# A change to a kernel

A Trainium2 kernel in Tile. Each change is traced through the code before it is run; then its result is given, and at the end why.

## The inputs

From the reference program:

~~~python
D_MODEL = 1024
BATCH = 1
SEQ = 256
DEPTH = 2
GRID_W = 64
CTX_LEN = 256
N_MIXERS = 3
N_MOD = 9
FFN_HIDDEN = 256 * ((8 * D_MODEL + 767) // 768)
FFN_RESIDUAL = 0.5
DN_HEAD_DIM = 128
DN_HEADS = D_MODEL // DN_HEAD_DIM
DN_CONV = 5
DN_CHUNK = 64
SWA_HEAD_DIM = 64
SWA_HEADS = D_MODEL // SWA_HEAD_DIM
SWA_KV_HEADS = SWA_HEADS // 4
WINDOW = 128
ATTN_BLOCK = 128
RET_HEADS = 4
RET_QK_DIM = D_MODEL // RET_HEADS
RET_V_DIM = 2 * RET_QK_DIM
RET_CHUNK = 128
ROPE_BASE = 10000.0
EPS = 1e-6
D_RNN = 1024
RNN_BLOCKS = 16
RNN_BLOCK = D_RNN // RNN_BLOCKS
CONV_WIDTH = 4
LRU_C = 8.0
N_HEADS = 16
QK_NOPE = 64
QK_ROPE = 32
V_HEAD = 64
Q_LORA = 384
KV_LORA = 256
ROPE_THETA = 10000.0
Q_BLOCK = 128
D_MIX = N_HEADS * V_HEAD
IN_WIDTH = 2 * D_RNN + Q_LORA + KV_LORA + QK_ROPE + 2 * D_MIX
D_FF = 3 * D_MODEL
FFN_CONV_WIDTH = 3
ALPHA = (2 * DEPTH) ** 0.25
BETA = (8 * DEPTH) ** -0.25
NEG_INF = -1e30
_drawn_inputs = setup_inputs
def setup_inputs(seed=0):
    out = dict(first_inputs(seed))
    for name, value in second_inputs(seed + 1).items():
        if name != "x":
            out[name + "_2"] = value
    return out
def setup_inputs(seed=0):
    import zlib
    import numpy as np
    out = dict(_drawn_inputs(seed))
    spreads = {}
    factors = {'norm_g': 6.241,
     'dn_o_gain': 8.0,
     'swa_q_gain': 8.0,
     'swa_k_gain': 8.0,
     'swa_sink': 8.0,
     'conv_b_2': 4.044,
     'gx_b_2': 8.0,
     'ga_b_2': 8.0,
     'q_norm_g_2': 8.0,
     'kv_norm_g_2': 8.0,
     'ffn_conv_b_2': 6.07}
    for name, (base, spread) in spreads.items():
        noise = np.random.default_rng([zlib.crc32(name.encode()), seed]).standard_normal(out[name].shape)
        drawn = base * np.exp(spread * noise) if base else spread * noise
        out[name] = __import__('jax').numpy.asarray(drawn.astype(out[name].dtype))
    for name, factor in factors.items():
        out[name] = (out[name] * factor).astype(out[name].dtype)
    return out
~~~

## The kernel

This version passes the check below. Parts that the changes do not touch are left out, as marked.

~~~python
import math
from contextlib import ExitStack
import concourse.bass as bass
import concourse.tile as tile
from concourse import mybir
from concourse._compat import with_exitstack
F32 = mybir.dt.float32
F32R = mybir.dt.float32r
BF16 = mybir.dt.bfloat16
I32 = mybir.dt.int32
AF = mybir.ActivationFunctionType
ALU = mybir.AluOpType
AX = mybir.AxisListType
P = 128
# ... lines 15 to 17 left out
NJ = 22
DN_H = 8
def f(ap):
    return ap.bitcast(F32)
def const_table():
# ... lines 23 to 25 left out
    c = {}
    c["ident"] = (j == t)
    c["ones"] = np.ones((P, P))
    c["tri_f"] = (j <= t)
    c["tri_b"] = (j >= t)
# ... lines 31 to 41 stand in the diff
        if w < 32:
            r[b * 64 + w + 32, o] = -1.0
        else:
            r[b * 64 + w - 32, o] = 1.0
    c["rot64"] = r
# ... lines 47 to 58 left out
    cols = (tok % 64).astype(np.float32)
    ang = np.concatenate([rows[:, None] * inv[None, :], cols[:, None] * inv[None, :]], axis=1)
# ... lines 61 to 64 left out
    cols_, off, parts = {}, 0, []
    for k, v in c.items():
        v = np.asarray(v, dtype=np.float32)
        cols_[k] = (off, v.shape[1])
        off += v.shape[1]
        parts.append(v)
    return cols_, np.ascontiguousarray(np.concatenate(parts, axis=1))
def bf_table():
# ... lines 73 to 76 left out
    parts = [
# ... lines 78 to 81 left out
    return np.ascontiguousarray(np.concatenate([np.asarray(p, np.float32) for p in parts], axis=1)).astype(ml_dtypes.bfloat16)
CONST_COLS = const_table()[0]
# ... lines 84 to 87 left out
PAR_SPEC = [
    ("norm_g", 48), ("ada_b", 144), ("dn_conv", 120), ("dn_o_gain", 1), ("swa_q_gain", 1), ("swa_k_gain", 1),
    ("conv_w_2", 64), ("conv_b_2", 16), ("gx_b_2", 16), ("ga_b_2", 16), ("lru_lambda_2", 16),
    ("q_norm_g_2", 6), ("kv_norm_g_2", 4), ("ln1_g_2", 16), ("ln1_b_2", 16), ("ffn_conv_w_2", 288),
    ("ffn_conv_b_2", 96), ("ln2_g_2", 16), ("ln2_b_2", 16), ("cond", 16),
# ... lines 93 to 103 left out
def layouts(a):
# ... lines 105 to 112 left out
    par = {n: vec(np.asarray(a[n])) for n, _ in PAR_SPEC if n in a and n not in ("swa_q_gain", "swa_k_gain")}
    par.update(swa_q_gain=gq, swa_k_gain=gk, cond=cond)
    o["par"] = np.ascontiguousarray(np.concatenate([par[n] for n, _ in PAR_SPEC], axis=1))
    row = np.concatenate([a["dn_dt_bias"].reshape(-1), a["dn_a_log"].reshape(-1), a["swa_sink"].reshape(-1)])
# ... lines 117 to 160 left out
def weave(items, extra):
    out, at = [], 0
    for n, it in enumerate(items):
# ... lines 164 to 166 left out
        at = upto
# ... lines 168 to 177 left out
    for part, e in zip(DN_ORDER, extra):
# ... lines 179 to 205 left out
class Ker:
    def __init__(self, ctx, tc, I, out):
        self.tc, self.I, self.out = tc, I, out
# ... lines 209 to 220 left out
        self.threads, self.done = [], set()
        self.order, self.at, self.loaded = pieces(), 0, 0
        self.fed, self.solving = set(), 0
        self.dm, self.cv, self.ahead = [], [], NRAW - 2
    def note(self, eng, op, a, k):
# ... lines 226 to 231 left out
        cols = sum(1 for x in ins if math.prod(x.shape[1:]) == 1)
# ... lines 233 to 270 left out
    def need(self, *aps, b=0, p=0, s=0, when=None, e=None):
        return aps, b, p, s, when, e
    def free_of(self, kind):
        return self.pools[kind][1] - len(self.live[kind])
    def spawn(self, gen, prio):
        self.threads.append([prio, self.n, gen, self.need()])
        self.n += 1
        self.threads.sort(key=lambda t: t[:2])
    def run(self):
        while self.threads:
            best = None
            for th in self.threads:
                aps, b, p, s, when, e = th[3]
# ... lines 284 to 301 left out
    def get(self, kind, shape, dt=F32):
# ... lines 303 to 307 left out
    def free(self, *tiles):
        for t in tiles:
            for s in self.live.values():
                if t.tensor.name in s:
                    s.remove(t.tensor.name)
                    break
            else:
                raise AssertionError(t.tensor.name)
    def bank(self):
        return self.get("p", (P, 512))
    def blk(self, dt=F32, shape=(P, 512)):
        return self.get("b", shape, dt)
    def small(self, n=64):
        return self.get("s", (P, 64))[:, :n]
    def par(self, name, i=None, n=1):
        o, w = PAR_COLS[name]
        if i is None:
            return self.par_t[:, o:o + w]
        return self.par_t[:, o + i:o + i + n]
    def cload(self, t, names):
        cols = [CONST_COLS[n] for n in names]
        lo, hi = cols[0][0], cols[-1][0] + cols[-1][1]
        self.nc.sync.dma_start(t[:, :hi - lo], self.I["const"][:, lo:hi])
        return [t[:, o - lo:o - lo + w] for o, w in cols]
    def flex(self, n):
        now = self.clock["tensor"]
        d = max(now, self.clock["vector"]) + 65 + 1.04 * n
        g = max(now, self.clock["gpsimd"]) + 60 + 2.28 * n + (BIAS if self.solving else 0)
        return self.nc.vector if d <= g else self.nc.gpsimd
    def source(self, key):
        I, n = self.I, key[0]
        if n in ("ada", "w1"):
            return I[n][key[1], key[2], key[3]] if n == "w1" else I[n][key[1], key[2], key[3]], 1024
        if n == "w2":
            lo, hi = 1024 * key[4], min(1024 * key[4] + 1024, NJ * P)
# ... lines 343 to 357 left out
    def fill(self):
        while self.loaded < len(self.order) and self.free_of("r") and len(self.dm) < self.ahead:
# ... lines 360 to 363 left out
            if len(src.shape) == 3:
                dst = dst.rearrange("p (t c) -> p t c", t=src.shape[1])
            self.nc.sync.dma_start(dst, src)
            self.dm.append((key, t, n))
            self.loaded += 1
    def convert(self):
        while self.free_of("w"):
            e = next((e for e in self.dm if e[0][0] != "ada"), None)
            if e is None:
# ... lines 373 to 376 left out
            h, lo = w[:, 0], w[:, 1]
            self.nc.scalar.copy(h[:, :n], t[:, :n])
            self.flex(n).tensor_tensor(lo[:, :n], t[:, :n], f(h[:, :n]), ALU.subtract)
            self.free(t)
            self.cv.append((key, h, lo))
            self.fill()
    def modulation(self, until=None):
        while self.order[self.at][0] == "ada" and until not in self.fed:
            self.fill()
            k, t, _ = self.dm.pop(0)
            assert k == self.order[self.at], (k, self.order[self.at])
            self.at += 1
            yield self.need(t, p=1)
            self.ada(k[1], k[2], k[3], t)
    def pull(self, *key):
        yield from self.modulation()
        assert self.order[self.at] == key, (self.order[self.at], key)
        self.at += 1
        self.fill()
        self.convert()
        k, h, lo = self.cv.pop(0)
        assert k == key
        self.fill()
        yield self.need(lo)
        return h, lo
    def mm3(self, ps, wh, wl, xh, xl, start, stop):
        nc = self.nc
        nc.tensor.matmul(ps, wh, xh, start=start, stop=False)
        nc.tensor.matmul(ps, wh, xl, start=False, stop=False)
        nc.tensor.matmul(ps, wl, xh, start=False, stop=stop)
    def linear(self, ps, W, nk, X, first=0, total=None, off=0, done=True):
# ... lines 408 to 413 stand in the diff
        if done:
            self.free(W[0])
    def linear2(self, n, keys, X):
        W, B = [], []
        for key in keys:
            w = yield from self.pull(*key)
            W.append(w)
        yield self.need(p=2)
        B = [self.bank() for _ in keys]
        for k in range(8):
            xh, xl = X[k]
            w = slice(k * P, k * P + P)
            yield self.need(xl)
            for (wh, wl), ps in zip(W, B):
# ... lines 428 to 430 left out
        return B
    def tile_out(self, n, key, X):
        W = yield from self.pull(*key)
        yield self.need(p=1)
        ps = self.bank()
        yield from self.linear(ps[:, :n], W, len(X), X)
        return ps
    def split(self, y, h, lo):
        self.nc.scalar.copy(h, y)
# ... lines 440 to 445 stand in the diff
            return t[:, 0], t[:, 1]
        return self.blk(F32R), self.blk(F32R)
    def free_pairs(self, X):
        for h, l in X:
# ... lines 450 to 452 left out
    def setup(self):
        nc, I = self.nc, self.I
        keep = lambda n, shape, dt=F32: self.keep.tile(list(shape), dt, name=n)
# ... lines 456 to 460 left out
        nc.sync.dma_start(c0, I["par"][:, o:o + w])
        nc.vector.memset(self.cond, 0.0)
        nc.scalar.activation(self.cond[:, :, 0:2], c0.rearrange("p (k r) -> p k r", r=2), AF.Silu)
        for k in range(8):
            nc.sync.dma_start(self.x[k], I["xt"][:, k])
        self.ident, self.ones = self.cload(keep("io", (P, 256)), ["ident", "ones"])
        nc.sync.dma_start(self.par_t, I["par"])
# ... lines 468 to 470 left out
        self.row = keep("row", (P, 48))
        nc.sync.dma_start(self.row, I["row"])
        self.half = keep("half", (P, 8))
        nc.vector.memset(self.half, 0.5)
# ... lines 475 to 479 left out
        nc.vector.tensor_scalar(self.cw, self.par("dn_conv"), 0.5, None, ALU.mult)
        self.hgain = keep("hgain", (P, 1))
        nc.vector.tensor_scalar(self.hgain, self.par("dn_o_gain"), 0.5, None, ALU.mult)
        self.gq = keep("gq", (P, 1))
        nc.vector.tensor_scalar(self.gq, self.par("swa_q_gain"), 0.125, None, ALU.mult)
# ... lines 485 to 491 left out
    def c4(self, t):
        return t.rearrange("p (c n) -> p c n", n=P)
# ... lines 494 to 497 left out
        ps = self.aps
# ... lines 499 to 506 left out
    def ada_end(self, i, slot, ps):
        nc = self.nc
        yield self.need(b=1)
# ... lines 510 to 512 left out
        yield self.need(t, p=1)
        pt = self.bank()
# ... lines 515 to 531 left out
    def has(self, *keys):
        return lambda: all(k in self.done for k in keys)
    def stat(self, k, lo, hi):
# ... lines 535 to 539 left out
        elif k == 7:
            self.last = sq
        else:
            self.flex(n).tensor_tensor(self.acc[:, :n], self.acc[:, :n], sq[:, :n], ALU.add)
            self.free(sq)
    def norm(self, i, sub, segs):
        nc = self.nc
        lo, hi = segs[0][0], segs[-1][1]
        n = hi - lo
        nch = n // P
        yield self.need(self.acc, p=1)
        st = self.bank()
        for m, t in enumerate((self.acc, self.last)):
# ... lines 553 to 557 left out
        self.free(self.acc, self.last)
# ... lines 559 to 563 left out
        nc.vector.tensor_tensor(dg[:, :n].rearrange("p (c t) -> p c t", t=P),
                                self.ident.unsqueeze(1).to_broadcast([P, nch, P]),
                                r[:, 0:nch].unsqueeze(2).to_broadcast([P, nch, P]), ALU.mult)
        self.free(r)
        yield from self.modulation((i, 3 * sub + 1))
        yield self.need(dg, p=1, when=self.has(("ada", i, 3 * sub), ("ada", i, 3 * sub + 1)))
        bc = self.bank()
        nc.tensor.matmul(bc[:, :n], self.ones, dg[:, :n])
        self.free(dg)
        T, X = [], []
        for k in range(10):
            if k < 8:
                t = self.blk()
                nc.vector.tensor_tensor(t[:, :n], self.x[k][:, lo:hi], bc[:, :n], ALU.mult)
                for a, b, w in segs:
                    nc.scalar.activation(t[:, a - lo:b - lo], t[:, a - lo:b - lo], AF.Identity,
                                         scale=self.gs[i][sub][:, k, w:w + 1], bias=self.mod[i][3 * sub][:, k, w:w + 1])
                T.append((t, self.pair(n)))
                nc.scalar.copy(T[k][1][0], t[:, :n])
            if k >= 2:
                t, (h, l) = T[k - 2]
                self.flex(n).tensor_tensor(l, t[:, :n], f(h), ALU.subtract)
                self.free(t)
                X.append((h, l))
        self.free(bc)
        return X
    def residual(self, k, ps, i, slot, segs, nxt):
        lo = segs[0][0]
        for a, b, w in segs:
            self.nc.vector.scalar_tensor_tensor(self.x[k][:, a:b], ps[:, a - lo:b - lo],
                                                self.mod[i][slot][:, k, w:w + 1], self.x[k][:, a:b], ALU.mult, ALU.add)
        if nxt:
            self.stat(k, *nxt)
# ... lines 597 to 603 stand in the diff
            else:
                pp = []
# ... lines 606 to 619 stand in the diff
            for m in range(3):
                W = yield from self.pull("w2", i, which, k, m)
                if m == 0:
                    yield self.need(p=1)
                    ps = self.bank()
                yield from self.linear(ps[:, :n], W, min(8, NJ - 8 * m), G, 8 * m, NJ)
            yield self.need(when=self.has(("ada", i, slot)))
            self.residual(k, ps[:, :n], i, slot, segs, nxt)
            self.free(ps)
        self.free_pairs(G)
    def gates(self, ps):
        nc = self.nc
        abt = self.blk()
        nc.scalar.copy(abt[:32], ps[:32])
        self.free(ps)
        yield self.need(abt, p=1)
        pt = self.bank()
        for c in range(4):
            nc.tensor.transpose(pt[:, 32 * c:32 * c + 32], abt[:32, c * P:(c + 1) * P], self.ident[:32, :32])
        self.free(abt)
        ab = pt[:, :128].rearrange("p (c n) -> p c n", n=32)
        bc = lambda o: self.row[:, o:o + 8].unsqueeze(1).to_broadcast([P, 4, 8])
        pre, u, l, den, z2, na = (self.small() for _ in range(6))
        v4 = lambda t, d: t[:, 32 * d:32 * d + 32].rearrange("p (c h) -> p c h", h=8)
        self.G = {n: self.small() for n in ("beta", "g", "gcc", "e1", "e2", "al")}
        beta, g, gcc, e1, e2, al = (self.G[n] for n in ("beta", "g", "gcc", "e1", "e2", "al"))
        for d in range(2):
            nc.vector.tensor_tensor(v4(pre, d), ab[:, :, 16 * d:16 * d + 8], bc(8 * d), ALU.add)
            nc.scalar.activation(v4(beta, d), ab[:, :, 16 * d + 8:16 * d + 16], AF.Exp, scale=-1.0)
        self.free(pt)
# ... lines 650 to 653 left out
        for d in range(2):
            nc.vector.scalar_tensor_tensor(v4(g, d), v4(l, d), -1.0,
                                           na[:, 8 * d:8 * d + 8].unsqueeze(1).to_broadcast([P, 4, 8]), ALU.mult, ALU.mult)
        self.free(pre, u, l, den, z2, na)
        yield self.need(g, p=1)
# ... lines 659 to 669 left out
        self.done.add("gates")
    def softplus(self, pre, u, l, den, z2):
        nc = self.nc
        nc.vector.scalar_tensor_tensor(u, pre, -1.0, pre, ALU.mult, ALU.max)
        nc.scalar.activation(u, u, AF.Exp, scale=-1.0)
# ... lines 675 to 688 left out
    def dn_tile(self, t, ps, s, name):
        nc = self.nc
        yield self.need(ps, b=2, e="scalar")
        acc = self.blk()
        pv = ps.rearrange("p (s t) -> p s t", s=2)
        av = acc.rearrange("p (s t) -> p s t", s=2)
        tap = lambda d: self.cw[:, 24 * d + t:24 * d + t + 1]
        nc.scalar.activation(acc, ps, AF.Copy, scale=tap(2))
# ... lines 697 to 702 left out
        yield self.need(acc, b=1, e="scalar")
        th = self.blk()
        nc.scalar.activation(th, acc, AF.Tanh)
        yield self.need(th, e="vector")
# ... lines 707 to 709 left out
    def dn_first(self, h, s):
        nc = self.nc
        yield self.need(s=2, when=lambda: "kf" in s)
# ... lines 713 to 725 left out
        yield self.need(k, p=1)
        kt = turned(k)
        yield self.need(kt, b=2, e="scalar")
        squares(kt, ssk)
        yield self.need(kt, b=1, e="scalar")
# ... lines 731 to 733 left out
        yield self.need(k, p=1)
# ... lines 735 to 737 left out
        yield self.need(ssk, s=2, e="vector", when=self.has("gates"))
# ... lines 739 to 747 left out
        yield self.need(b=1)
        dg = s["dg"] = self.blk(F32, (P, 8, 32))
        DM = []
        for d in range(2):
# ... lines 752 to 757 left out
            nt = s["nt", d] = self.blk()
# ... lines 759 to 762 left out
            mask = self.bf("ge" if d == 0 else "le").unsqueeze(1).to_broadcast([P, 4, P])
            nc.vector.tensor_tensor(self.c4(dm), self.c4(gb), mask, ALU.add)
            yield self.need(dm, b=1, e="scalar")
            for c in range(4):
                nc.scalar.activation(self.ch(dm, c), self.ch(dm, c), AF.Exp, bias=self.gcol("gcc", d, c, h))
# ... lines 768 to 770 left out
            yield self.need(dm, nt)
            self.flex(512).tensor_tensor(nt, nt, dm, ALU.mult)
            yield self.need(nt, e="vector" if d == 0 else "scalar")
            for b in range(4):
                r = slice(32 * b, 32 * b + 32)
                src = self.c4(nt)[r, :, r]
# ... lines 777 to 779 left out
                else:
                    nc.scalar.copy(dst, src)
            DM.append(dm)
        self.free(kk)
        self.spawn(self.dn_solve(h, s), 1)
        yield self.need(when=lambda: "qf" in s)
        q = s["qf"]
        yield self.need(q, p=2)
# ... lines 788 to 792 left out
        yield self.need(qt, b=1, e="scalar")
# ... lines 794 to 800 left out
        for d in range(2):
            yield self.need(s["qg", d])
            self.flex(512).tensor_tensor(s["qg", d], q, s["qg", d], ALU.mult)
        self.free(q)
        yield self.need(when=lambda: "vf" in s)
        v = s["vf"]
        yield self.need(v, p=1)
        vt = turned(v)
        self.free(v)
        yield self.need(vt, nk, b=1, e="vector")
        s["v"] = self.blk()
        nc.vector.tensor_tensor(self.c4(s["v"]), self.c4(vt), nk.unsqueeze(2).to_broadcast([P, 4, P]), ALU.mult)
        self.free(vt, nk)
        self.done.add(("first", h))
    def dn_solve(self, h, s):
        nc = self.nc
        dg = s["dg"]
        yield self.need(dg, b=1, when=lambda: self.free_of("r") > 0)
# ... lines 819 to 821 left out
        tr = self.blk()
        t = tr[:32, :256]
        d1 = self.dr.tile([8, P, 32], F32, tag="d1", name=self.nm("d1"))
        nc.sync.dma_start(d1.rearrange("s p i -> p s i"), dg)
# ... lines 826 to 902 stand in the diff
        yield self.need(when=self.has(("first", h)))
        ps = yield from prod(tt, s["v"])
        yield self.need(ps, b=1, e="vector")
        u = s["u", d] = self.blk()
        nc.vector.tensor_tensor(c4(u), c4(ps), cc[:, 4 * d:4 * d + 4].unsqueeze(2).to_broadcast([P, 4, P]), ALU.mult)
        self.free(ps)
        yield self.need(b=1)
# ... lines 910 to 919 stand in the diff
        cc = s["c"]
        yield self.need(when=self.has(("inv", h, 0), ("inv", h, 1)))
        self.free(s["k"], s["v"])
        yield self.need(b=2, p=3, s=1)
# ... lines 924 to 967 left out
        on = V[0]
        nc.vector.tensor_tensor(self.c4(on), self.c4(o), rs.unsqueeze(2).to_broadcast([P, 4, P]), ALU.mult)
        self.free(o, V[1])
        yield self.need(on, p=1)
        ps = self.bank()
        for c in range(4):
            nc.tensor.transpose(self.ch(ps, c), self.ch(on, c), self.ident)
        nc.scalar.activation(on, ps, AF.Copy, scale=self.hgain)
        self.free(ps, s["c"], s["ss"], sso)
        self.OT[h] = on
        self.done.add(("ot", h))
        yield self.need(when=self.has(("z", h)))
        self.flex(512).tensor_tensor(on, on, self.Z[h], ALU.mult)
        self.free(self.Z[h])
        yield self.need(on, b=2, when=self.has("dnx"))
        self.Y[h] = self.pair(512)
        self.split(on, *self.Y[h])
        self.free(on)
        self.done.add(("y", h))
    def deltanet(self, X, i, segs, nxt):
        nc = self.nc
        away = self.dr.tile([P, 8, 512], F32, tag="away", name=self.nm("away"))
# ... lines 990 to 1004 stand in the diff
        self.spawn(self.gates(ps), 0)
        def heads(h):
            yield self.need(b=ROOM, s=2, when=self.has(("mz", h - FLIGHT)) if h >= FLIGHT else None)
            s = {"h": h}
            for name, t in (("kf", 8 + h), ("qf", h), ("vf", 16 + h)):
                ps = yield from self.tile_out(512, ("dn_in", 0, t), X)
                self.spawn(self.dn_tile(t, ps, s, name), 5)
                if name == "kf":
                    self.spawn(self.dn_first(h, s), 3)
        def silu(h, ps):
            yield self.need(ps, b=1, e="scalar")
            z = self.Z[h] = self.blk()
            nc.scalar.activation(z, ps, AF.Tanh, scale=0.5)
# ... lines 1018 to 1020 left out
            self.done.add(("z", h))
        def gate(h):
            yield self.need(b=6)
            ps = yield from self.tile_out(512, ("dn_in", 0, 24 + h), X)
            self.spawn(silu(h, ps), 5)
        for what, h in sum(DN_ORDER, []):
            yield from (heads(h) if what == "h" else gate(h))
        yield self.need()
        self.free_pairs(X)
        self.done.add("dnx")
        yield self.need(b=8 + 16)
        self.x = [self.blk() for _ in range(8)]
        for k in range(8):
            nc.sync.dma_start(self.x[k], away[:, k])
        for k in range(8):
            yield self.need(when=self.has(*[("y", h) for h in range(8)]))
            ps = yield from self.tile_out(512, ("dn_out", 0, k), self.Y)
# ... lines 1038 to 1044 stand in the diff
        cos, sin = self.cload(cs, ["swa_cos", "swa_sin"])
        rot, = self.cload(rb[:, :P], ["rot64"])
        bd64, = self.cload(rb[:, P:], ["bd64"])
        kpad = [[self.blk() for s in range(2)] for g in range(4)]
        for g in range(4):
# ... lines 1050 to 1063 left out
        def rope(y, out):
# ... lines 1065 to 1068 left out
            t, t2 = t[:, :256], t[:, 256:]
            self.flex(256).tensor_tensor(t, y, cos, ALU.mult)
            nc.vector.tensor_tensor(t2, ps[:, :256], sin, ALU.mult)
            self.free(ps)
            self.flex(256).tensor_tensor(out, t, t2, ALU.add)
            self.free(t)
        def keys(t, ps):
# ... lines 1076 to 1081 left out
            nc.vector.tensor_copy(rx.rearrange("p (n d) -> p n d", d=64), r.unsqueeze(2).to_broadcast([P, 8, 64]))
            self.free(r)
            yield self.need(rx, p=1)
            bc = self.bank()
            for c in range(4):
                nc.tensor.matmul(self.ch(bc, c), self.ch(rx, c), self.ident)
            self.free(rx)
            nc.scalar.activation(y, ps, AF.Copy, scale=self.par("swa_k_gain"))
            self.free(ps)
            nc.vector.tensor_tensor(y, y, bc, ALU.mult)
            self.free(bc)
            yield from rope(y[:, 256:512], y[:, 256:512])
            for s in range(2):
                for o in range(2):
                    (nc.scalar.copy if o else nc.vector.tensor_copy)(kpad[2 * t + s][o][64 * o:64 * o + 64, :], y[64 * s:64 * s + 64, :])
            self.free(y)
            self.done.add(("k", t))
        def queries(t, ps):
            yield self.need(b=3)
            sq, q = self.blk(), self.blk()
            nc.scalar.activation(q[:, :256], ps[:, :256], AF.Copy, scale=self.gq)
# ... lines 1103 to 1112 left out
        def block(t, b, q, r):
# ... lines 1114 to 1120 left out
            for s in range(2):
                sp = self.bank()
                nc.tensor.matmul(sp, q, kpad[g][s], start=True, stop=False)
                lo = 384 if b == 0 else 256
# ... lines 1125 to 1143 left out
            for s in range(2):
# ... lines 1145 to 1148 left out
                pt = self.blk()
# ... lines 1150 to 1165 left out
        B = yield from self.linear2(512, [("swa_qk", 0, 8), ("swa_qk", 0, 9)], X)
# ... lines 1167 to 1191 left out
        for k in range(8):
            W = yield from self.pull("swa_out", 0, k)
# ... lines 1194 to 1236 left out
        nc.scalar.activation(self.cos, n, AF.Sin, scale=-1.0, bias=hp)
        self.free(rn)
        yield self.need(s=5)
# ... lines 1240 to 1247 left out
    def x2(self, k):
        return self.x[k][:, 256:512]
    def split_x(self):
        X = []
        for k in range(8):
            p = self.pair(256)
            self.split(self.x2(k), *p)
            X.append(p)
        return X
    def add_norm(self, k, ps, scale):
        nc = self.nc
        x = self.x2(k)
        nc.vector.scalar_tensor_tensor(x, ps, scale / ALPHA, x, ALU.mult, ALU.add)
        if k == 0:
# ... lines 1262 to 1265 left out
            nc.scalar.activation(self.shift[:, :256], b[:, :256], AF.Copy, scale=1.0 / P)
            self.free(b)
        self.flex(256).tensor_tensor(x, x, self.shift[:, :256], ALU.subtract)
        s = self.blk()
        if k in (0, 7):
            nc.scalar.copy(s[:, :256], x)
            nc.scalar.activation(s[:, 256:], x, AF.Square)
            if k:
                self.last = s
# ... lines 1275 to 1277 left out
        else:
            nc.scalar.activation(s[:, 256:], x, AF.Square)
            self.flex(256).tensor_tensor(self.acc[:, :256], self.acc[:, :256], x, ALU.add)
            self.flex(256).tensor_tensor(self.acc[:, 256:], self.acc[:, 256:], s[:, 256:], ALU.add)
            self.free(s)
    def layer_norm(self, g, b, last=False):
        nc = self.nc
        yield self.need(self.acc, p=1)
        st = self.bank()
        for m, t in enumerate((self.acc, self.last)):
# ... lines 1288 to 1291 left out
        self.free(self.acc, self.last)
# ... lines 1293 to 1297 left out
        nc.vector.scalar_tensor_tensor(sq, sq, EPS / ALPHA ** 2, rs[:, 0:2], ALU.add, ALU.subtract)
# ... lines 1299 to 1301 left out
        nc.vector.tensor_tensor(self.c4(dg), self.ident.unsqueeze(1).to_broadcast([P, 4, P]),
                                rs.unsqueeze(2).to_broadcast([P, 4, P]), ALU.mult)
        self.free(r)
        yield self.need(dg, p=1)
        bc = self.bank()
# ... lines 1307 to 1323 stand in the diff
        nc = self.nc
        out = []
        yield self.need(p=2, s=1)
        st = self.bank()
        sqs = []
        for m in range(n):
            ps = yield from self.tile_out(256, ("w_in", l, first + m), X)
            y, sq = self.blk(), self.blk()
            nc.scalar.activation(sq[:, :256], ps[:, :256], AF.Square)
            nc.scalar.activation(y[:, :256], ps[:, :256], AF.Copy, scale=self.par(gain, l * n + m))
            self.free(ps)
            p = self.pair(256)
            self.split(y[:, :256], *p)
            self.free(y)
            out.append(p)
            sqs.append(sq)
# ... lines 1340 to 1350 left out
    def rope(self, y, out):
        nc = self.nc
        yield self.need(y, p=1, b=1)
        ps = self.bank()
        nc.tensor.matmul(ps[:, :256], self.rot32, y)
        t = self.blk()
        self.flex(256).tensor_tensor(t[:, :256], y, self.cos, ALU.mult)
# ... lines 1358 to 1361 left out
    def keys_rope(self, ps):
        nc = self.nc
        yield self.need(b=2)
        kr = self.blk()
        nc.scalar.copy(kr[:, :256], ps[:, :256])
        self.free(ps)
        yield from self.rope(kr[:, :256], lambda t, t2: nc.vector.tensor_tensor(kr[64:96, 256:], t[64:96], t2[64:96], ALU.add))
        yield self.need(kr)
        for t in range(8):
            nc.scalar.copy(self.K[t][64:96], kr[64:96, 256:].unsqueeze(1).to_broadcast([32, 2, 256]))
        self.free(kr)
        self.done.add(("kr", self.l))
    def query_rope(self, t, ps):
        nc = self.nc
        yield self.need(b=2)
        y = self.blk()
        nc.scalar.copy(y[:, :256], ps[:, :256])
# ... lines 1379 to 1386 left out
    def recurrence(self, l, t, ps, bd):
# ... lines 1388 to 1390 left out
        tap = lambda d: self.par("conv_w_2", l * 32 + d * 8 + t)
# ... lines 1392 to 1406 left out
        nc.scalar.activation(th, th, AF.Tanh, scale=ns, bias=ns)
# ... lines 1408 to 1419 left out
        yield self.need(when=self.has(*[("rnn", l, t) for t in range(8)]))
# ... lines 1421 to 1430 left out
    def attend(self, l, t, rq):
        nc = self.nc
        Q, K, V = self.Q[t], self.K[t], self.V
        yield self.need(Q, K, rq, p=2, b=2, s=1)
# ... lines 1435 to 1463 left out
        for s in range(2):
# ... lines 1465 to 1468 left out
            pt = self.blk()
# ... lines 1470 to 1484 left out
        yield self.need(o, b=1, when=self.has(("gate", l, t)))
# ... lines 1486 to 1491 left out
        self.M[t] = self.pair(256)
# ... lines 1493 to 1495 left out
    def mixer(self, l, X):
        nc, I = self.nc, self.I
        self.l = l
        yield self.need(when=self.has("columns"))
        self.Q = [self.blk(F32, (P, 2, 256)) for _ in range(8)]
        self.K = [self.blk(F32, (P, 2, 256)) for _ in range(8)]
        self.T, self.GG, self.TB, self.M = ([None] * 8 for _ in range(4))
# ... lines 1503 to 1508 left out
        ps = yield from self.tile_out(256, ("w_in", l, 5), X)
# ... lines 1510 to 1526 left out
        for t2 in range(6):
            W = yield from self.pull("w_uq", l, t2)
# ... lines 1529 to 1540 left out
        yield self.need(when=self.has(("scan", l)))
# ... lines 1542 to 1549 left out
        for t4 in range(2):
            W = yield from self.pull("w_uk", l, t4)
            for s in range(4):
# ... lines 1553 to 1555 left out
                yield from self.linear(ps[:, :256], W, 2, kvl, off=256 * s, done=(s == 3))
                for e in range(2):
                    r = slice(64 * e, 64 * e + 64)
# ... lines 1559 to 1561 left out
        for k in range(2):
            w = yield from self.pull("w_uv", l, k)
            Wv.append(w)
        self.V = [self.blk() for _ in range(4)]
        for c in range(2):
            for n in range(2):
                yield self.need(p=1)
                ps = self.bank()
                for k in range(2):
                    xh, xl = kvl[k]
                    w = slice(512 * n, 512 * n + 512)
                    self.mm3(ps, self.ch(xh, c), self.ch(xl, c), Wv[k][0][:, w], Wv[k][1][:, w], k == 0, k == 1)
                    yield
                nc.scalar.activation(self.V[2 * c + n], ps, AF.Copy, scale=rk[:, c:c + 1])
# ... lines 1576 to 1578 left out
        yield self.need(when=self.has(("kr", l), *[("qr", l, t) for t in range(4)]))
        for t in range(8):
            yield self.need(b=4)
            self.spawn(self.attend(l, t, rq), 2)
            for a in range(2):
                ps = yield from self.tile_out(256, ("w_in", l, (22, 30)[a] + t), X)
# ... lines 1585 to 1587 left out
                nc.scalar.activation(dst, ps[:, :256], AF.Tanh, scale=0.5)
                self.free(ps)
            self.done.add(("gate", l, t))
        self.free_pairs(X)
        for k in range(8):
            W = yield from self.pull("w_out", l, k)
            yield self.need(p=1)
            ps = self.bank()
            for t in range(8):
                if k == 0:
                    yield self.need(when=self.has(("m", l, t)))
                yield self.need(self.M[t][1])
                xh, xl = self.M[t]
                w = slice(t * P, t * P + P)
                self.mm3(ps[:, :256], W[0][:, w], W[1][:, w], xh, xl, t == 0, t == 7)
            self.free(W[0])
            yield from self.add_norm(k, ps[:, :256], 0.5)
            self.free(ps)
        self.free_pairs(self.M)
        self.free(*self.V, rq, rk)
        X = yield from self.layer_norm(("ln1_g_2", 8 * l), ("ln1_b_2", 8 * l))
# ... lines 1609 to 1640 stand in the diff
                W = yield from self.pull("w_down", l, k, m)
                if m == 0:
                    yield self.need(p=1)
                    ps = self.bank()
                yield from self.linear(ps[:, :256], W, 8, G, 8 * m, 24)
            yield from self.add_norm(k, ps[:, :256], 1.0)
            self.free(ps)
        self.free_pairs(G)
        X = yield from self.layer_norm(("ln2_g_2", 8 * l), ("ln2_b_2", 8 * l), last=(l == 1))
        return X
    def main(self, upto):
        both, lat = (CTX, LAT), (LAT,)
# ... lines 1653 to 1656 left out
        for i in range(2):
# ... lines 1658 to 1668 left out
            if i == 1:
                self.spawn(self.columns(), 4)
# ... lines 1671 to 1675 left out
        X = self.split_x()
# ... lines 1677 to 1683 left out
SOLVE_DVE = ()
# ... lines 1685 to 1691 left out
def block_stack_kernel(ctx, tc, I, out, upto=99):
# ... lines 1693 to 1696 left out
    K.spawn(K.main(upto), 9)
# ... lines 1698 to 1711 left out
    I = {k[3:]: nc.dram_tensor(k, v.shape, _mybir.dt.from_np(v.dtype), kind="ExternalInput").ap() for k, v in arrays.items()}
# ... lines 1713 to 1718 left out
~~~

## The check

Each version is built for the chip and then run in the instruction-level simulator with its race detector on. The run must end, and the outputs must be finite and agree with the reference within bounds. A version can fail by a data race, a semaphore race, a deadlock, NaN or inf, wrong values, a read of memory that it has not written, or a refusal by the build. The simulator fills memory that was never written with NaN and refuses most reads of bytes that still belong to an earlier tile. Tile gives a tile its slot at its first write; tiles of one tag take their slots in the order in which the code first writes them, while other ready work may be reordered; a deadlock over slots is found when the kernel is built.

## Change 1, to the kernel above

~~~diff
--- before.py
+++ after.py
@@ -31,11 +31,8 @@
     c["sfx_f"] = (j > t)
     c["sfx_b"] = (j < t)
     c["bd64"] = (j // 64 == t // 64)
-    s64 = (j // 64 == t // 64) & (j // 32 != t // 32)
-    c["b64_f"] = s64 & (j // 32 > t // 32)
-    c["b64_b"] = s64 & (j // 32 < t // 32)
-    c["b128_f"] = (j // 64 > t // 64)
-    c["b128_b"] = (j // 64 < t // 64)
+    c["odd16"] = (i % 32 >= 16)[:, None]
+    c["even16"] = (i % 32 < 16)[:, None]
     r = np.zeros((P, P))
     for o in range(P):
         b, w = divmod(o, 64)
@@ -408,6 +405,8 @@
         total = nk if total is None else total
         for k in range(nk):
             w = slice(off + k * P, off + (k + 1) * P)
+            if X[first + k] is None:
+                yield self.need(when=lambda: X[first + k] is not None)
             xh, xl = X[first + k]
             yield self.need(xl)
             self.mm3(ps, W[0][:, w], W[1][:, w], xh, xl, first + k == 0, first + k == total - 1)
@@ -440,6 +439,14 @@
         n = math.prod(y.shape[1:])
         psum = y.space == bass.MemoryType.PSUM
         (self.nc.vector if psum else self.flex(n)).tensor_tensor(lo, y, f(h), ALU.subtract)
+    def parts(self, y, out, n):
+        cols = math.prod(y.shape[1:])
+        yield self.need(y, b=1 if cols == 256 else 2, e="scalar")
+        h, lo = self.pair(cols)
+        self.nc.scalar.copy(h, y)
+        yield self.need(h)
+        self.flex(cols).tensor_tensor(lo, y, f(h), ALU.subtract)
+        out[n] = (h, lo)
     def pair(self, n):
         if n == 256:
             t = self.blk(F32R, (P, 2, 256))
@@ -597,7 +604,16 @@
     def ffn(self, i, which, X, segs, nxt):
         nc = self.nc
         n = segs[-1][1] - segs[0][0]
-        G = []
+        G = [None] * NJ
+        def gated(j, pp):
+            yield self.need(pp[0], b=1, e="scalar")
+            g = self.blk()
+            nc.scalar.activation(g[:, :n], pp[0][:, :n], AF.Silu)
+            yield self.need(g, pp[1], e="vector")
+            nc.vector.tensor_tensor(g[:, :n], g[:, :n], pp[1][:, :n], ALU.mult)
+            self.free(*pp)
+            yield from self.parts(g[:, :n], G, j)
+            self.free(g)
         for j in range(NJ):
             if j == 0:
                 pp = yield from self.linear2(n, [("w1", i, which, 0), ("w1", i, which, NJ)], X)
@@ -606,14 +622,7 @@
                 for s in range(2):
                     ps = yield from self.tile_out(n, ("w1", i, which, s * NJ + j), X)
                     pp.append(ps)
-            g = self.blk()
-            nc.scalar.activation(g[:, :n], pp[0][:, :n], AF.Silu)
-            nc.vector.tensor_tensor(g[:, :n], g[:, :n], pp[1][:, :n], ALU.mult)
-            self.free(*pp)
-            p = self.pair(n)
-            self.split(g[:, :n], *p)
-            self.free(g)
-            G.append(p)
+            self.spawn(gated(j, pp), 5)
         self.free_pairs(X)
         slot = 6 * which + 2
         for k in range(8):
@@ -826,77 +835,131 @@
         nc.sync.dma_start(x, d1.rearrange("s (b j) i -> (s b) (j i)", b=4))
         yield self.need(x)
         self.free(dg)
-        xv = x.rearrange("s (j i) -> s j i", i=32)
-        for j in range(1, 31):
-            m = 31 - j
-            eng = nc.gpsimd if h not in SOLVE_DVE else nc.vector
-            tv = t[:, :m * j].rearrange("s (a b) -> s a b", b=j)
-            eng.tensor_tensor(tv, xv[:, j + 1:, j:j + 1].to_broadcast([32, m, j]),
-                              xv[:, j:j + 1, 0:j].to_broadcast([32, m, j]), ALU.mult)
-            eng.tensor_tensor(xv[:, j + 1:, 0:j], xv[:, j + 1:, 0:j], tv, ALU.add)
-            yield self.need(x, e=eng.name)
+        def part(j0, j1, i0, i1):
+            return bass.AP(tensor=x.tensor, offset=x.offset + 32 * j0 + i0,
+                           ap=[list(x.ap[0]), [16 * 33, 2], [32, j1 - j0], [1, i1 - i0]])
+        for j in range(1, 15):
+            m = 15 - j
+            tv = t[:, :2 * m * j].rearrange("s (e a b) -> s e a b", e=2, b=j)
+            low = part(j + 1, 16, 0, j)
+            nc.gpsimd.tensor_tensor(tv, part(j + 1, 16, j, j + 1).to_broadcast([32, 2, m, j]),
+                                    part(j, j + 1, 0, j).to_broadcast([32, 2, m, j]), ALU.mult)
+            nc.gpsimd.tensor_tensor(low, low, tv, ALU.add)
+            yield self.need(x, e="gpsimd")
         self.free(tr)
         self.solving -= 1
         nc.vector.memset(x[:, 0:1024:33], 1.0)
         yield self.need(x)
         d2 = self.dr.tile([8, P, 32], F32, tag="d2", name=self.nm("d2"))
         nc.sync.dma_start(d2.rearrange("s (b j) i -> (s b) (j i)", b=4), x)
-        yield self.need(b=1)
+        yield self.need(b=2)
         self.free(xr)
-        back = self.blk(F32, (P, 8, 32))
-        nc.sync.dma_start(back, d2.rearrange("s p i -> p s i"))
+        back = self.blk(F32, (P, 2, 8, 32))
+        nc.sync.dma_start(back[:, 0], d2.rearrange("s p i -> p s i"))
         self.fill()
-        yield self.need(back, when=self.has(("mz", h - 2)))
-        mz = self.mz[h % 2]
+        self.spawn(self.dn_join(h, s, back), 2)
+    def dn_join(self, h, s, back):
+        nc = self.nc
+        a, at = back[:, 0], back[:, 1]
+        quarter = lambda n: slice(32 * n, 32 * n + 32)
+        yield self.need(a, b=1, e="vector")
+        tmp = self.blk()
+        t0 = tmp[:, 0:128].rearrange("p (c i) -> p c i", i=16)
+        t1 = tmp[:, 128:256].rearrange("p (c i) -> p c i", i=32)
+        t2 = tmp[:, 256:512].rearrange("p (c i) -> p c i", i=64)
+        nc.vector.transpose(at, a)
+        yield self.need(at, p=1)
+        ps = self.bank()
+        pv = ps[:, :128].rearrange("p (c i) -> p c i", i=16)
+        for b in range(4):
+            r = slice(32 * b, 32 * b + 16)
+            for c in range(8):
+                nc.tensor.matmul(pv[quarter(b), c], at[r, c], a[r, c, 0:16])
+        yield self.need(ps, e="vector")
+        nc.vector.tensor_scalar(t0, pv, self.odd16, None, ALU.mult)
+        self.free(ps)
+        yield self.need(t0, p=1)
+        ps = self.bank()
+        pv = ps[:, :128].rearrange("p (c i) -> p c i", i=16)
+        for b in range(4):
+            for c in range(8):
+                nc.tensor.matmul(pv[quarter(b), c], at[quarter(b), c], t0[quarter(b), c])
+        yield self.need(ps, e="vector")
+        nc.vector.scalar_tensor_tensor(a[:, :, 0:16], a[:, :, 0:16], self.even16, pv, ALU.mult, ALU.add)
+        self.free(ps)
+        nc.vector.transpose(at, a)
+        yield self.need(at, when=self.has(("mz", h - 2)))
+        mz, xf = self.mz[h % 2], self.xf[:, h % 2]
+        M, MT = (a[:, 0:4], at[:, 4:8]), (at[:, 0:4], a[:, 4:8])
         for d in range(2):
-            yield self.need(back, e="vector")
             for b in range(4):
-                r = slice(32 * b, 32 * b + 32)
-                (nc.vector.tensor_copy if b % 2 else nc.scalar.copy)(self.c4(mz[d])[r, :, r], back[r, 4 * d:4 * d + 4])
-        self.free(back)
+                r = quarter(b)
+                if b // 2 == d:
+                    nc.vector.tensor_copy(xf[r, :, quarter(b % 2)], M[d][r])
+                (nc.scalar.copy if b % 2 else nc.vector.tensor_copy)(self.c4(mz[d])[r, :, r], MT[d][r])
+        yield self.need(p=1)
+        ps = self.bank()
+        pv = ps[:, :128].rearrange("p (c i) -> p c i", i=32)
+        fg = [(d, 2 * q + d, 2 * q + 1 - d) for d in range(2) for q in range(2)]
+        N = [self.c4(s["nt", d]) for d in range(2)]
+        for d, f, g in fg:
+            for c in range(4):
+                nc.tensor.matmul(pv[quarter(g), c], N[d][quarter(f), c, quarter(g)], M[d][quarter(f), c])
+        yield self.need(ps, e="vector")
+        nc.vector.tensor_copy(t1, pv)
+        self.free(ps)
+        yield self.need(t1, p=2)
+        ps = self.bank()
+        pt = self.bank()
+        pv, pw = (y[:, :128].rearrange("p (c i) -> p c i", i=32) for y in (ps, pt))
+        for d, f, g in fg:
+            for c in range(4):
+                if f // 2 == d:
+                    nc.tensor.matmul(pv[quarter(g), c], MT[d][quarter(g), c], t1[quarter(g), c])
+        for d, f, g in fg:
+            for c in range(4):
+                nc.tensor.matmul(pw[quarter(f), c], t1[quarter(g), c], MT[d][quarter(g), c])
+        yield self.need(ps, e="vector")
         for d in range(2):
+            r = quarter(1 + d)
+            nc.vector.tensor_copy(xf[r, :, quarter(d)], pv[r])
+        self.free(ps)
+        for d, f, g in fg:
+            (nc.scalar.copy if d else nc.vector.tensor_copy)(self.c4(mz[d])[quarter(f), :, quarter(g)], pw[quarter(f)])
+        self.free(pt)
+        yield self.need(self.xf, p=1)
+        ps = self.bank()
+        pv = ps[:, :256].rearrange("p (c i) -> p c i", i=64)
+        FG = [(d, slice(64 * d, 64 * d + 64), slice(64 * (1 - d), 64 * (1 - d) + 64)) for d in range(2)]
+        for d, F, G in FG:
+            for c in range(4):
+                nc.tensor.matmul(pv[G, c], N[d][F, c, G], xf[F, c])
+        yield self.need(ps, e="vector")
+        nc.vector.tensor_copy(t2, pv)
+        self.free(ps, back)
+        yield self.need(t2, *mz, p=1)
+        ps = self.bank()
+        pv = ps[:, :256].rearrange("p (c i) -> p c i", i=64)
+        for d, F, G in FG:
+            for c in range(4):
+                nc.tensor.matmul(pv[F, c], t2[G, c], self.c4(mz[d])[G, c, G])
+        yield self.need(ps, e="vector")
+        for d, F, G in FG:
+            (nc.scalar.copy if d else nc.vector.tensor_copy)(self.c4(mz[d])[F, :, G], pv[F])
+        self.free(ps, tmp)
+        for d in range(2):
+            self.free(s["nt", d])
             self.spawn(self.dn_inverse(h, d, s, mz[d]), 2)
         self.spawn(self.dn_scan(h, s), 1)
-    def dn_inverse(self, h, d, s, a):
+    def dn_inverse(self, h, d, s, tt):
         nc = self.nc
         cc, c4 = s["c"], self.c4
-        mb = lambda m: m.unsqueeze(1).to_broadcast([P, 4, P])
         def prod(lhs, rhs):
             yield self.need(lhs, rhs, p=1)
             ps = self.bank()
             for c in range(4):
                 nc.tensor.matmul(self.ch(ps, c), self.ch(lhs, c), self.ch(rhs, c))
             return ps
-        def added(lhs, rhs, m, out=None):
-            ps = yield from prod(lhs, rhs)
-            yield self.need(ps, e="vector", b=0 if out is not None else 1)
-            out = self.blk() if out is None else out
-            nc.vector.tensor_tensor(out, ps, m, ALU.add)
-            self.free(ps)
-            return out
-        def masked(lhs, rhs, mask):
-            ps = yield from prod(lhs, rhs)
-            yield self.need(ps, b=1, e="vector")
-            t = self.blk()
-            nc.vector.tensor_tensor(c4(t), c4(ps), mb(mask), ALU.mult)
-            self.free(ps)
-            return t
-        nt = s["nt", d]
-        yield self.need(a, b=4, e="vector")
-        at = self.blk()
-        nc.vector.transpose(at, a)
-        m1, m1t = (a, at) if d == 0 else (at, a)
-        t1 = yield from masked(nt, m1, self.b64[d])
-        m2 = yield from added(m1t, t1, m1)
-        m2t = yield from added(t1, m1t, m1t)
-        self.free(at, t1)
-        self.done.add(("mz", h, d))
-        if ("mz", h, 1 - d) in self.done:
-            self.done.add(("mz", h))
-        t2 = yield from masked(nt, m2, self.b128[d])
-        self.free(nt, m2)
-        tt = yield from added(t2, m2t, m2t, m2t)
-        self.free(t2)
         yield self.need(b=2)
         ke = self.blk()
         self.flex(512).tensor_tensor(c4(ke), c4(s["k"]), self.gall("e1", d, h), ALU.mult)
@@ -910,10 +973,13 @@
         kd = s["kd", d] = self.blk()
         self.flex(512).tensor_tensor(c4(kd), c4(s["k"]), self.gall("e2", d, h), ALU.mult)
         ps = yield from prod(ke, tt)
+        self.done.add(("mz", h, d))
+        if ("mz", h, 1 - d) in self.done:
+            self.done.add(("mz", h))
         yield self.need(ps, e="scalar")
-        nc.scalar.copy(tt, ps)
-        s["w", d] = tt
-        self.free(ps, ke)
+        nc.scalar.copy(ke, ps)
+        s["w", d] = ke
+        self.free(ps)
         self.done.add(("inv", h, d))
     def dn_scan(self, h, s):
         nc = self.nc
@@ -990,15 +1056,15 @@
         for k in range(8):
             nc.sync.dma_start(away[:, k], self.x[k])
         self.free(*self.x)
-        c1, c2 = self.blk(), self.blk()
+        c1, c2, c3 = self.blk(), self.blk(), self.blk()
         a = self.cload(c1, ["tri_f", "tri_b", "sfx_f", "sfx_b"])
         self.tri, self.sfx = a[:2], a[2:]
-        a = self.cload(c2, ["b64_f", "b64_b", "b128_f", "b128_b"])
-        self.b64, self.b128 = a[:2], a[2:]
+        self.odd16, self.even16 = self.cload(c2[:, :2], ["odd16", "even16"])
         self.mz = [[self.blk() for d in range(2)] for _ in range(2)]
-        for m in self.mz:
+        for m in (*self.mz, [c3]):
             for t in m:
                 nc.gpsimd.memset(t, 0.0)
+        self.xf = c3.rearrange("p (h c i) -> p h c i", h=2, i=64)
         self.done |= {("mz", -1), ("mz", -2)}
         self.OT, self.Z, self.Y = [None] * 8, [None] * 8, [None] * 8
         ps = yield from self.tile_out(512, ("dn_in", 0, 32), X)
@@ -1038,7 +1104,7 @@
             self.residual(k, ps, i, 5, segs, nxt)
             self.free(ps)
         self.free_pairs(self.Y)
-        self.free(c1, c2, *self.mz[0], *self.mz[1], *self.G.values())
+        self.free(c1, c2, c3, *self.mz[0], *self.mz[1], *self.G.values())
     def swa(self, X, i, segs, nxt):
         nc = self.nc
         cs, rb = self.blk(), self.blk()
@@ -1307,17 +1373,20 @@
         nc.tensor.matmul(bc, self.ones, dg)
         self.free(dg)
         X = []
-        for k in range(8):
-            x = self.x2(k)
-            nc.vector.tensor_tensor(x, x, bc[:, :256], ALU.mult)
-            nc.vector.tensor_tensor(x, x, bc[:, 256:], ALU.add)
-            nc.scalar.activation(x, x, AF.Identity, scale=self.par(g[0], g[1] + k), bias=self.par(b[0], b[1] + k))
-            if last:
-                nc.sync.dma_start(self.out[:, k], x)
-            else:
-                p = self.pair(256)
-                self.split(x, *p)
-                X.append(p)
+        for k in range(10):
+            if k < 8:
+                x = self.x2(k)
+                nc.vector.tensor_tensor(x, x, bc[:, :256], ALU.mult)
+                nc.vector.tensor_tensor(x, x, bc[:, 256:], ALU.add)
+                nc.scalar.activation(x, x, AF.Identity, scale=self.par(g[0], g[1] + k), bias=self.par(b[0], b[1] + k))
+                if last:
+                    nc.sync.dma_start(self.out[:, k], x)
+                else:
+                    X.append(self.pair(256))
+                    nc.scalar.copy(X[k][0], x)
+            if k >= 2 and not last:
+                h, lo = X[k - 2]
+                self.flex(256).tensor_tensor(lo, self.x2(k - 2), f(h), ALU.subtract)
         self.free(bc)
         return X
     def latent(self, l, first, n, gain, X):
@@ -1609,32 +1678,37 @@
         return X
     def conv_ffn(self, l, X):
         nc = self.nc
-        G = []
+        G = [None] * 24
+        def half(t, ps, a):
+            tap = lambda d: self.par("ffn_conv_w_2", l * 144 + d * 48 + t)
+            yield self.need(ps, e="scalar")
+            nc.scalar.activation(a, ps[:, :256], AF.Identity, scale=tap(2), bias=self.par("ffn_conv_b_2", l * 48 + t))
+            for d in range(2):
+                yield self.need(a, e="vector")
+                o = 2 - d
+                nc.vector.scalar_tensor_tensor(a[:, o:], ps[:, :256 - o], tap(d), a[:, o:], ALU.mult, ALU.add)
+            self.free(ps)
+        def gate(j, ps, cb):
+            a = cb[:, :256]
+            yield from half(j, ps, a)
+            yield self.need(a, e="scalar")
+            nc.scalar.activation(a, a, AF.Gelu_apprx_tanh)
+        def value(j, ps, cb):
+            a, b = cb[:, :256], cb[:, 256:]
+            yield from half(24 + j, ps, b)
+            yield self.need(a, b)
+            self.flex(256).tensor_tensor(a, a, b, ALU.mult)
+            yield from self.parts(a, G, j)
+            self.free(cb)
         for j in range(24):
             B = None
             if j == 0:
                 B = yield from self.linear2(256, [("w_up", l, 0), ("w_up", l, 24)], X)
+            yield self.need(b=1)
             cb = self.blk()
-            for s in range(2):
-                t = 24 * s + j
-                if B:
-                    ps = B[s]
-                else:
-                    ps = yield from self.tile_out(256, ("w_up", l, t), X)
-                a = cb[:, 256 * s:256 * s + 256]
-                tap = lambda d: self.par("ffn_conv_w_2", l * 144 + d * 48 + t)
-                nc.scalar.activation(a, ps[:, :256], AF.Identity, scale=tap(2), bias=self.par("ffn_conv_b_2", l * 48 + t))
-                for d in range(2):
-                    o = 2 - d
-                    nc.vector.scalar_tensor_tensor(a[:, o:], ps[:, :256 - o], tap(d), a[:, o:], ALU.mult, ALU.add)
-                self.free(ps)
-            a, b = cb[:, :256], cb[:, 256:]
-            nc.scalar.activation(a, a, AF.Gelu_apprx_tanh)
-            self.flex(256).tensor_tensor(a, a, b, ALU.mult)
-            g = self.pair(256)
-            self.split(a, *g)
-            self.free(cb)
-            G.append(g)
+            for s, part in enumerate((gate, value)):
+                ps = B[s] if B else (yield from self.tile_out(256, ("w_up", l, 24 * s + j), X))
+                self.spawn(part(j, ps, cb), 5)
         self.free_pairs(X)
         for k in range(8):
             for m in range(3):
~~~

### Trace

1. Hunks in order.
- `const_table`: four block masks out; `odd16`, `even16` in, [128,1] each, built from `i`.
- `linear`: yields while `X[first + k]` is None.
- `parts`: new deferred hi/lo split, pool "b".
- `ffn`: gating becomes thread `gated`; `G` preallocated.
- `dn_solve`: elimination on two 16×16 blocks through a hand-built AP on `x`; `back` becomes (128,2,8,32).
- `dn_join`: new; DVE transposes, small matmuls on partition quarters and halves, PSUM banks from pool "p", writes `mz` and `xf`.
- `dn_inverse`: takes `mz[d]` as `tt`; `w` goes to `ke`; the "mz" flag moves.
- `deltanet`: `c3` zeroed as `xf`; `c2[:, :2]` holds the masks.
- `layer_norm`: lo half delayed two trips.
- `conv_ffn`: threads `gate` and `value` share `cb`.

2. Constants. The name `i` is defined, if at all, in left-out lines 23 to 25. `cload(c2[:, :2], ...)` loads two adjacent one-element columns, and both are written before `dn_join` reads them.

3. `part` AP. `x` is [32, 1024] with row 32 per `j`. Step 16·33 = 528 moves 16 rows and 16 columns. At j=1, m=14, `low` starts at 64 and ends at 64+528+13·32 = 1008. At j=14, m=1, it starts at 480 and ends at 480+528+13 = 1021 < 1024. At j=7, `tv` takes 2·8·7 = 112 of 256 columns. Only dim 0 steps partitions, so the pattern stays inside the row. The diagonal `memset` at stride 33 covers both sub-blocks.

4. First matmul group in `dn_join`. The bank is `ps`, one [128,512] fp32 tile:
`nc.tensor.matmul(pv[quarter(b), c], at[r, c], a[r, c, 0:16])`.
- b=0: K = partitions 0–15, output quadrant 0, tile (0,0), columns 16c.
- b=2: K = partitions 64–79, output quadrant 2, tile (64,64).
- b=3: K = partitions 96–111, output quadrant 3, tile (96,96).

Four row tiles therefore write one bank. The Trainium skill, "PSUM — Partial Sum Buffer", quotes the vendor that different row tiles cannot access the same bank at once and that software must synchronise them. Its measured collision is narrower, covering the same bank × quadrant. Here each row tile owns its own quadrant, so this group breaks the vendor's wording but not the measured case. Nothing orders (b=0, c=7) against (b=1, c=0) except queue order, and Tile gives two TensorE instructions only that. The suspicion stays open.

5. Algebra at the 16→32 level. Take `a` = [[A,0],[N,B]]. The product `at[r]ᵀ·a[r, 0:16]` is [A;N]·A, and `odd16` keeps NA. The second product gives `a·t0` = [0; B·N·A]. The update `a*even16 + pv` leaves [A; BNA] in columns 0–15. The sign agrees with the additive elimination of step 3. Every matmul is single, so bit clearing by `first_mm` leaves the neighbouring data readable. The second group again uses row tile = quadrant = b.

6. Third group. `fg` = (0,0,1), (0,2,3), (1,1,0), (1,3,2).
- `pv[quarter(g)]` from row tile f: row tiles 0, 2, 1, 3 write quadrants 1, 3, 0, 2. These are distinct quadrants of one bank, the same open case as step 4.
- All of `pv` [128,4,32] is written before `tensor_copy(t1, pv)`.

7. Fourth and fifth groups.
- `f // 2 == d` selects (0,0,1) and (1,3,2), so `ps` gets quadrants 1 and 2. The copy loop reads exactly `quarter(1)` and `quarter(2)`.
- `pw[quarter(f)]` is written for all four f.
- Readers of `pt`: VectorE takes quadrants 0 and 2, ScalarE takes 1 and 3. Tile serialises same-bank pairs of different engines within a tensor, which orders them.
- Each copy keeps input and output on the same start partition.

8. `xf` coverage for d=0. Rows 0–31 × columns 0–31 and rows 32–63 × columns 32–63 come from `M[0]`, and rows 32–63 × columns 0–31 from `pv`. The fourth block is zero from `memset(c3)` and is never written. For d=1 the off-diagonal block is rows 64–95 × columns 32–63, the upper position, matching `M[1] = at[:, 4:8]`. The slot h%2 is rewritten only after ("mz", h−2), which is set later than that head's `xf` reads.

9. Halves. In `pv[G, c]` from `N[d][F, c, G]`, d=0 has rows 0–63 writing partitions 64–127, and d=1 has rows 64–127 writing 0–63. These are two 64-row tiles into one bank on disjoint quadrants. The last group mirrors this. It reads `mz[d][G, c, G]`, whose three non-zero blocks were written in steps 7 and 8 and whose fourth is zero. `mz[0]` ends upper triangular and `mz[1]` lower triangular, and the same blocks are overwritten for each head, so the zeros survive reuse.

10. Operand legality. VectorE ops with two tensors take one SBUF input and one PSUM input. The pointer scalars `odd16` and `even16` start at partition 0. The GpSimd ops touch SBUF only. `nc.vector.transpose` on [128, 8, 32] fp32 is a 32×32 block transpose. Whether a K=16 operand at partition 96 builds depends on the builder; start partitions 0/32/64/96 match the tile rule in the Trainium skill, "TensorE: Matmul & The Clock Gate".

11. `dn_inverse`. The flag ("mz", h, d) is set after `prod(ke, tt)` is traced, the last printed read of `tt`. `nc.scalar.copy(ke, ps)` follows the matmuls that read `ke`, and Tile tracks that WAR. `mz[d]` is not freed here. The lines of `dn_scan` that free `w` are left out.

12. `ffn`. `G[j]` is set only after both halves are traced, and `linear` waits on None. `free_pairs(G)` comes after the first k has met all 22 entries. `pp` is freed once, inside `gated`.

13. `conv_ffn`. `cb` is allocated, then `gate` and `value` run as separate threads. The question is whether `value` can trace `a*b` before `gate` traces the Gelu.
- `gate` has four yields before its Gelu. `value` has four before its multiply and is spawned a whole `tile_out` later, except at j=0, where both spawn together.
- At j=0 both banks come from `linear2`, and `gate` sorts first by `(prio, n)`. No `when=` flag enforces the order.
- The choice logic of `run` is left out, so this remains a possible wrong-value path and not a shown one.

14. `layer_norm`. At k=2 the lo half of `x2(0)` is formed from `x` and `h`, both final since k=0. At k=9 it handles index 7. With `last`, `X` stays empty and the branch is skipped.

15. Slots. `deltanet` holds one more block (`c3`). `dn_join` adds `tmp` and at most two banks, while `dn_inverse` sheds its four temporaries. Pool sizes are left out.

16. Weighing. The indices, coverage and algebra of steps 3, 5, 7, 8 and 9 close. Two suspicions remain. The first is that every new group in `dn_join` sends matmuls from different row tiles into one PSUM tile with only queue order between them. This is present on every schedule, from head 0, and no line separates the writes. Against it stands only the quadrant separation, which is clean if the detector tracks bank × quadrant. The second is the unflagged Gelu order in step 13, which comes later and is merely possible. The first to be met is (b=0, c=7) against (b=1, c=0) in the first `dn_join` group, so the forecast is a PSUM bank conflict, with a pass the main alternative.

Verdict before the run: it fails with a data race (chance of passing: 36 in 100).

### Result

The version passed the check.

## Why change 1 passed

A near version failed with a data race:

~~~text
PsumBankConflict: PSUM bank conflict (core 0): PE WRITE(p_591_3694) and the earlier PE WRITE(p_591_3694) both use PSUM bank 4, partitions 64-95, and nothing orders them: the earlier instruction is PE instruction #2234 and engine PE is only synchronized with PE instructions through #2205. PSUM collision: two Tensor Engine matmuls from different row tiles (stationary operands at SBUF partitions 64 and 96, tiling mode 32x32) write the same PSUM bank quadrant (partitions 64-95 and 64-95) without ordering. The PE array runs different row tiles of one tiling mode concurrently; on trn2 this is NRT error 1004 (PSUM_COLLISION) at 4 or more fp32 columns per matmul and silently wrong sums at 1-2 column [cut]
~~~

From that version to this one:

~~~diff
--- before.py
+++ after.py
@@ -909,21 +909,23 @@
         nc.vector.tensor_copy(t1, pv)
         self.free(ps)
-        yield self.need(t1, p=1)
+        yield self.need(t1, p=2)
         ps = self.bank()
-        pv = ps[:, :256].rearrange("p (m c i) -> p m c i", m=2, i=32)
+        pt = self.bank()
+        pv, pw = (y[:, :128].rearrange("p (c i) -> p c i", i=32) for y in (ps, pt))
         for d, f, g in fg:
             for c in range(4):
                 if f // 2 == d:
-                    nc.tensor.matmul(pv[quarter(g), 0, c], MT[d][quarter(g), c], t1[quarter(g), c])
+                    nc.tensor.matmul(pv[quarter(g), c], MT[d][quarter(g), c], t1[quarter(g), c])
         for d, f, g in fg:
             for c in range(4):
-                nc.tensor.matmul(pv[quarter(f), 1, c], t1[quarter(g), c], MT[d][quarter(g), c])
+                nc.tensor.matmul(pw[quarter(f), c], t1[quarter(g), c], MT[d][quarter(g), c])
         yield self.need(ps, e="vector")
         for d in range(2):
             r = quarter(1 + d)
-            nc.vector.tensor_copy(xf[r, :, quarter(d)], pv[r, 0])
+            nc.vector.tensor_copy(xf[r, :, quarter(d)], pv[r])
+        self.free(ps)
         for d, f, g in fg:
-            (nc.scalar.copy if d else nc.vector.tensor_copy)(self.c4(mz[d])[quarter(f), :, quarter(g)], pv[quarter(f), 1])
-        self.free(ps)
+            (nc.scalar.copy if d else nc.vector.tensor_copy)(self.c4(mz[d])[quarter(f), :, quarter(g)], pw[quarter(f)])
+        self.free(pt)
         yield self.need(self.xf, p=1)
         ps = self.bank()
~~~

The deciding rule, from the message: matmuls from different row tiles of one tiling mode may not write one bank quadrant unordered. The exposed place is the two groups that read `t1`. The `f // 2 == d` group writes quadrant 1 from row tile 32 and quadrant 2 from row tile 64. The next group writes `quarter(f)` from row tile `quarter(g)`: quadrants 0, 2, 1, 3 from rows 32, 96, 0, 64.

The near version put both groups in one bank, `pv[..., 0, c]` and `pv[..., 1, c]`. Quadrant 2 then took rows 64 and 96, the message's pair ("partitions 64 and 96", "64-95"), at 32 columns each. Quadrant 1 had the same overlap (rows 32 and 0), which the message does not show. `pt = self.bank()` with `pw` separates them, so each quadrant of each bank in `dn_join` has one row tile.

The Trainium skill, "PSUM — Partial Sum Buffer", measures the same bank × quadrant case, but its vendor quote bars different row tiles from one bank altogether, which is wider than the message. The passing version still shares banks across row tiles; on the chip that is not run. The unflagged Gelu order also stands in it and gave correct values.

The trace in hindsight. Step 16 went wrong. It conceded the separation "is clean if the detector tracks bank × quadrant", yet forecast a conflict at (b=0, c=7) against (b=1, c=0). Step 4 had already found that pair outside "the measured case": `pv[quarter(b), c]` gives each row tile its own quadrant. The wider vendor wording was assumed to be the enforced rule.

Step 7 listed output quadrants for `ps` and `pw` but not their row tiles, and never asked why `p=2` and a second bank appear. Listing both would have shown quadrants 1 and 2 reached from two row tiles each, and split only by `pt = self.bank()`.

Two smaller errors: step 9 credits steps 7 and 8 with the diagonal blocks of `mz`, which come from the `MT[d][r]` copy. Step 10's "one SBUF input and one PSUM input" holds in `dn_join`, but not for the subtractions in `parts` and `layer_norm` when `flex` picks VectorE.

To carry over. When a change adds matmuls on partition quarters or halves, list for each PSUM bank the pairs (row tile, output quadrant) across all groups that write it, not group by group. The conflict that the message reports is two row tiles on one quadrant of one bank, and in the near version their columns were disjoint.
